# A change to a kernel

A Trainium2 kernel in raw Bass. Each change is traced through the code before it is run; then its result is given, and at the end why.

## The inputs

From the reference program:

~~~python
D_MODEL = 1024
BATCH = 1
SEQ = 256
DEPTH = 1
GRID_W = 64
CTX_LEN = 256
NORM_EPS = 1e-6
N_MOD = 6
NA_HEADS = 16
NA_HEAD_DIM = 64
NA_WIDTH = NA_HEADS * NA_HEAD_DIM
NA_KH = 8
NA_KW = 16
ROPE_BASE = 10000.0
SSD_WIDTH = 2 * D_MODEL
SSD_HEAD_DIM = 64
SSD_HEADS = SSD_WIDTH // SSD_HEAD_DIM
SSD_GROUPS = 4
SSD_STATE = 128
SSD_CONV = 5
SSD_CHUNK = 128
SSD_XBC = SSD_WIDTH + 2 * SSD_GROUPS * SSD_STATE
N_EXPERTS = 16
EXPERT_FF = 2048
EC_CAPACITY_FACTOR = 2
IN_COLS = 3 * NA_WIDTH + SSD_WIDTH + SSD_XBC + 2 * SSD_HEADS + 2 * D_MODEL
DEPTH_2 = 2
HEAD_DIM = 64
A_HEADS = 4
A_VDIM = 2 * HEAD_DIM
B_HEADS = 8
B_BRANCHES = ((128, 1), (512, 4), (2048, 16))
B_BLOCK = 128
C_HEADS = 16
C_Q_RANK = 384
C_KV_RANK = 256
C_NOPE = 64
C_ROPE = 32
C_VDIM = 64
C_SCALE = (C_NOPE + C_ROPE) ** -0.5
IDX_HEADS = 8
IDX_DIM = 64
IDX_ROPE = 32
TOPK_MAX = 256
Q_BLOCK = 128
D_FF = 4 * D_MODEL
PLE_DIM = 256
ROPE_THETA = 10000.0
EPS = 1e-6
N_EVEN = (DEPTH_2 + 1) // 2
F32 = jnp.float32
def setup_inputs(seed=0):
    out = dict(first_inputs(seed))
    for name, value in second_inputs(seed + 1).items():
        if name != "x":
            out[name + "_2"] = value
    return out
def setup_inputs(seed=0):
    import zlib
    import numpy as np
    out = dict(_drawn_inputs(seed))
    spreads = {}
    factors = {'norm_post_ffn': 3.268,
     'na_rpb': 7.136,
     'ssd_d_skip': 4.442,
     'g_cq_2': 2.743,
     'g_ckv_2': 5.435}
    for name, (base, spread) in spreads.items():
        noise = np.random.default_rng([zlib.crc32(name.encode()), seed]).standard_normal(out[name].shape)
        drawn = base * np.exp(spread * noise) if base else spread * noise
        out[name] = jnp.asarray(drawn.astype(out[name].dtype))
    for name, factor in factors.items():
        out[name] = (out[name] * factor).astype(out[name].dtype)
    return out
~~~

## The kernel

This version passes the check below. Parts that the changes do not touch are left out, as marked.

~~~python
from contextlib import ExitStack
import numpy as np
import concourse.bass as bass
from concourse import mybir
F32 = mybir.dt.float32
F32R = mybir.dt.float32r
ALU = mybir.AluOpType
ACT = mybir.ActivationFunctionType
AX = mybir.AxisListType
P = 128
L = 256
TT = L // P
D = 1024
KT = D // P
EPS = 1e-6
NEG = -1e30
# ... lines 17 to 21 left out
SSD_W, SSD_HEADS, SSD_G, SSD_N, CONV = 2048, 32, 4, 128, 5
GB = SSD_W // SSD_G // P
# ... lines 24 to 26 left out
C_HEADS, CQ, CKV, CROPE, CNOPE = 16, 384, 256, 32, 64
# ... lines 28 to 92 left out
def layouts(v):
# ... lines 94 to 105 left out
    pc = [col(a["b_ada"][0])] + [col(a["norm_" + n][0]) for n in ("pre_mix", "post_mix", "pre_ffn", "post_ffn")]
# ... lines 107 to 122 left out
    bias = np.where(ok[None], a["na_rpb"][0][:, dr, dc], f(NEG)).astype(f)
# ... lines 124 to 144 left out
def build(nc, d, out):
    es = ExitStack()
    with es:
        def sb(name, shape, dt=F32):
            return es.enter_context(nc.sbuf_tensor(name, shape, dt))
        def sem(name):
            return es.enter_context(nc.semaphore(name))
# ... lines 152 to 161 left out
        hT_lo = nc.alloc_sbuf_tensor_at("hT_lo", [P, KT, 2 * L], F32R, offset=late_at)
# ... lines 163 to 171 left out
        mod = sb("mod", [P, 48])
        modc = sb("modc", [P, 16])
        mul1 = sb("mul1", [P, 2, KT])
# ... lines 175 to 180 left out
        bank = [es.enter_context(nc.psum_tensor(f"bank{i}", [P, 512], F32)) for i in range(8)]
# ... lines 182 to 187 left out
        def pc(name, i, n=1):
            return pcol[:, PCOL[name] + i:PCOL[name] + i + n]
        ident, ones = cm("ident"), cm("ones")
# ... lines 191 to 203 left out
        consts_in = sem("consts_in")
        tables_in = sem("tables_in")
        x_in = sem("x_in")
        slot_full = [sem(f"slot_full{i}") for i in range(SLOTS)]
        chunk_used = sem("chunk_used")
        stage_end = sem("stage_end")
        eps_ready = sem("eps_ready")
        gemm_ready, gemm_freed = sem("gemm_ready"), sem("gemm_freed")
        rows_ready = sem("rows_ready")
        dve_step, act_step, pool_step = sem("dve_step"), sem("act_step"), sem("pool_step")
        grow_in, grow_loaded = sem("grow_in"), sem("grow_loaded")
        sT_ready, ada_ready, ada_copied, ada_cols, ada_done = (sem(n) for n in (
# ... lines 216 to 223 stand in the diff
            "raw_ready", "swap_ready", "swap_freed", "rope_done"))
        bias_in = [sem(f"bias_in{i}") for i in range(3)]
        att_scores, att_biased, att_exp, att_probs, att_turned, att_copied, att_out, att_stored = (sem(n) for n in (
            "att_scores", "att_biased", "att_exp", "att_probs", "att_turned", "att_copied", "att_out", "att_stored"))
        counts = {}
        def stepper(eng, s):
            def link(ins):
                counts[id(s)] = counts.get(id(s), 0) + 1
                ins.then_inc(s, 1)
                eng.wait_ge(s, counts[id(s)])
            return link
        barriers = {}
        def end_stage(eng, who):
            barriers[who] = barriers.get(who, 0) + 1
            eng.drain().then_inc(stage_end, 1)
            eng.wait_ge(stage_end, 4 * barriers[who])
        ADA_AFTER = {"q0": (("ada4", 1),), "k0": (("ada5", 1),), "v0": (("ada6", 1), ("ada7", 1)),
                     "q1": (("ada8", 1),), "k1": (("ada9", 1),), "v1": (("ada10", 1), ("ada11", 1))}
        GROUP, groups = {}, 0
        for name, n in ([(n, c) for h in (0, 1) for t in "qkv" for n, c in ((f"{t}{h}", 4),) + ADA_AFTER[f"{t}{h}"]] + [("dt", 1)]
                        + [(f"{t}{g}", n) for g in range(SSD_G) for t, n in (("xs", 4), ("bc", 2), ("z", 4))]
                        + [("gates", 16), ("na", 8), ("ssd", 8)]
                        + [("aq", 4), ("ak", 4), ("av", 2), ("bq", 4), ("bk", 4), ("bv", 2), ("up0", 32), ("ple0", 8)]
# ... lines 247 to 276 left out
        for h in (0, 1):
            for i, t in enumerate("qkv"):
# ... lines 279 to 347 left out
        hi_made, lo_made = sem("hi_made"), sem("lo_made")
# ... lines 349 to 352 left out
        def split_upper(act, name):
            c = CHUNK[name]
            act.wait_ge(slot_full[c % SLOTS], slot_count(c))
            act.copy(halves_of(name, ring_parts)[1], halves_of(name, ring)[0]).then_inc(hi_made, 1)
        def split_lower(pool, name):
            lo, hi = halves_of(name, ring_parts)
            pool.wait_ge(hi_made, SPLIT.index(name) + 1)
            pool.tensor_tensor(lo, halves_of(name, ring)[0], hi, ALU.subtract).then_inc(lo_made, 1)
        def split_after(split, eng, name):
            later = NAME_OF.get(CHUNK[name] + 3)
            if later in SPLIT:
                split(eng, later)
# ... lines 365 to 380 left out
        def feat_groups(pe, name, blocks, rows, t0, t1, first, n_groups):
            for i in range(n_groups):
                n, block = first + i, blocks + i
                w = split_chunk(pe, name if name in CHUNK else f"{name}_{block // 2}")
                c = block % 2 * P
                if n >= 4:
                    pe.wait_ge(gemm_freed, n - 3)
                for k in range(KT):
                    last = product3(pe, bank[n % 4][:, 0:t1 - t0], [x[:, k, c:c + P] for x in w], [x[:, k, t0:t1] for x in rows],
                                    k == 0, k == KT - 1)
                last.then_inc(gemm_ready, 1)
        def token_groups(pe, name, rows, tiles, first):
            for u in range(2):
                w = split_chunk(pe, f"{name}_{u}")
                for i in range(tiles):
# ... lines 396 to 398 left out
                    for k in range(4):
                        last = product3(pe, bank[n % 4][:, :], [x[:, 4 * u + k, i * P:(i + 1) * P] for x in rows], [x[:, k, :] for x in w],
# ... lines 401 to 405 left out
        def feat_groups_whole(pe, name, blocks, act, t0, t1, first, n_groups):
# ... lines 407 to 409 left out
            for i in range(n_groups):
# ... lines 411 to 413 left out
                for k in range(kt):
                    last = pe.matmul(bank[n % 4][:, 0:t1 - t0], w[:, k, (blocks + i) * P:(blocks + i + 1) * P],
                                     act[:, k, t0:t1], start=k == 0, stop=k == kt - 1)
# ... lines 417 to 450 left out
        def first_norm_act(act, src, junk):
            link = stepper(act, act_step)
            n = len(src)
            for i, s in enumerate(src):
                act.activation(junk[i], s, ACT.Square, accum_out=small[:, i:i + 1]).then_inc(sq_done, 1)
            nrm["act"][0] += n
            act.wait_ge(sq_done, nrm["act"][0])
            act.activation(small[:, 8:8 + n], small[:, 0:n], ACT.Sqrt, bias=epsc[:, :], scale=1.0 / D).then_inc(std_done, 1)
        def first_norm_dve(dve, src, xn):
# ... lines 460 to 462 left out
            dve.wait_ge(std_done, nrm["dve"][0])
            link(dve.reciprocal(small[:, 16:16 + n], small[:, 8:8 + n]))
            for i, s in enumerate(src):
                dve.tensor_scalar(xn[i], s, small[:, 16 + i:17 + i], None, ALU.mult).then_inc(xn_done, 1)
        def first_turn_pe(pe, xn):
            n = len(xn)
            nrm["pe"][0] += n
            pe.wait_ge(xn_done, nrm["pe"][0])
            for k in range(KT):
# ... lines 472 to 480 stand in the diff
        x_halves = [[xres[:, t, 512 * h:512 * h + 512] for h in range(2)] for t in range(TT)]
        hn = work[:, 0:KT * L].rearrange("p (k l) -> p k l", k=KT)
        hn_hi = parts_in_work("hn_hi", [P, KT, L], 0)
        xnm = work[:, KT * L:KT * L + TT * D].rearrange("p (t n) -> p t n", t=TT)
        AFTER_N = KT * L + TT * D
        hn_lo = parts_in_work("hn_lo", [P, KT, L], AFTER_N)
        def root_of_rows(act, halves, junk, c, done):
            link = stepper(act, act_step)
            for h, (ready, n, src) in enumerate(halves):
                act.wait_ge(ready, n)
                link(act.activation(junk[h], src, ACT.Square, accum_out=small[:, c + h:c + h + 1]))
                if h == 0:
                    link(act.activation(small[:, c + 2:c + 3], small[:, c:c + 1], ACT.Identity, bias=epsc[:, :], scale=1.0 / D))
            act.activation(small[:, c + 3:c + 4], small[:, c + 1:c + 2], ACT.Sqrt, bias=small[:, c + 2:c + 3], scale=1.0 / D).then_inc(done, 1)
# ... lines 495 to 504 left out
        def turn_tile(pe, end, t):
# ... lines 506 to 511 left out
            for j in range(2):
                for k in range(4):
                    last = pe.transpose(bank[2 * t + j][:, k * P:(k + 1) * P], src[:, (4 * j + k) * P:(4 * j + k + 1) * P], ident)
                last.then_inc(turn_ready, 1)
        def turned_tile(dve, end, t, mul=None, add=None, parts=False):
            link = stepper(dve, dve_step)
            for j in range(2):
# ... lines 519 to 523 left out
                elif add is None:
# ... lines 525 to 528 left out
                    link(dve.tensor_tensor(hn_hi[:, 4 * j:4 * j + 4, t * P:(t + 1) * P], src, m, ALU.mult))
                    for k in range(4):
                        i = 4 * j + k
                        dve.scalar_tensor_tensor(hn_lo[:, i, t * P:(t + 1) * P], src[:, k, :], mul[:, i:i + 1],
                                                 hn_hi[:, i, t * P:(t + 1) * P], ALU.mult, ALU.subtract)
                else:
                    for k in range(4):
                        i = 4 * j + k
                        dve.tensor_scalar(dst[:, k, :], src[:, k, :], mul[:, i:i + 1], add[:, i:i + 1], ALU.mult, ALU.add)
# ... lines 538 to 543 left out
        def close_dve(dve, end, tmp, mul=None, add=None, parts=False):
            link = stepper(dve, dve_step)
            for t in range(TT):
# ... lines 547 to 549 left out
                for h in range(2):
# ... lines 551 to 553 left out
                    dve.tensor_tensor(x, x, tmp[:, 2 * t + h, :], ALU.add).then_inc(x_done, 1)
                if end in NORMED:
                    norm_dve(dve, end, t)
                turned_tile(dve, end, t, mul, add, parts)
# ... lines 558 to 560 left out
        hT_hi = parts_in_work("hT_hi", [P, KT, 2 * L], 0)
        hT = hT_hi, hT_lo
        h_whole = r1.take(KT, 2 * L)
        xn1 = r1.take(4, D)
        x_early = r1.take(TT, D)
        ctx_in = r1.take(TT, D)
# ... lines 567 to 572 stand in the diff
            act.dma_start(ctx_in, d["ctx"].rearrange("(t p) n -> p t n", p=P)).then_inc(x_in, 16)
            act.wait_ge(consts_in, 16 * N_CONSTS)
            act.wait_ge(pads_ready, 1)
            act.activation(sT[:, :, 0:2], cc, ACT.Silu).then_inc(sT_ready, 1)
            act.wait_ge(x_in, 32)
# ... lines 578 to 593 stand in the diff
            for k in range(KT):
                j = k % 4
                last = pe.matmul(b[32 * j:32 * j + 32, :], sT[:, k, :], w[:, k, :], start=k < 4, stop=k >= 4, tile_position=(0, 32 * j))
            return last
        def ada_turn(pe, first, n, rows, b):
            for i in range(4 * n):
                last = pe.matmul(b[:, 2 * i:2 * i + 2], rows[:, i // 4, (i % 4) * P:(i % 4 + 1) * P], pick[:, :], start=True, stop=True)
# ... lines 601 to 608 left out
        def ada_dve(dve):
# ... lines 610 to 613 left out
            p4 = ident.rearrange("p (j i) -> p i j", i=32)
            link(dve.tensor_reduce(pick[:, :], p4[:, 0:2, :], AX.X, ALU.add))
# ... lines 616 to 618 left out
                dve.wait_ge(ada_ready, i + 1)
                dve.tensor_copy(ada_rows[:, i, :], bank[i][:, :]).then_inc(ada_copied, 1)
            dve.wait_ge(ada_cols, 1)
            n = 4 * ADA_FIRST
            cols = bank[4][:, 0:2 * n].rearrange("p (b i) -> p i b", i=2)
# ... lines 624 to 639 stand in the diff
        def ada_rest_dve(dve):
            link = stepper(dve, dve_step)
            dve.wait_ge(ada_cols, 2)
            n0 = 4 * ADA_FIRST
            cols = bank[7][:, 0:2 * (48 - n0)].rearrange("p (b i) -> p i b", i=2)
            link(dve.tensor_tensor(mod[:, n0:48], cols[:, 0, :], pc("b_ada", n0, 48 - n0), ALU.add))
            link(dve.scalar_tensor_tensor(mul2[:, :], mod[:, 32:40], 1.0, pc("pre_ffn", 0, 8), ALU.add, ALU.mult))
            link(dve.tensor_tensor(gain[:, 0, :], mod[:, 16:24], pc("post_mix", 0, 8), ALU.mult))
            link(dve.tensor_tensor(gain[:, 1, :], mod[:, 40:48], pc("post_ffn", 0, 8), ALU.mult))
        pick = sb("pick", [P, 2])
        def grow_dve_in(dve, i, gdiag):
            for k in range(KT):
                dve.tensor_scalar(gdiag[:, k, :], ident, gain[:, i, k:k + 1], None, ALU.mult).then_inc(gdiag_ready, 1)
# ... lines 653 to 664 left out
        def rope_act(act, group, extra=None):
# ... lines 666 to 670 left out
            if extra is not None:
                dst, src = extra
                link = stepper(act, act_step)
                link(act.copy(dst, src))
            act.copy(raw[:, n % 2, :], bank[group % 4][:, 0:L]).then_inc(gemm_freed, 1)
        def rope_pe(pe, group, swap):
            n = rope_n["pe"]
            rope_n["pe"] += 1
            pe.wait_ge(gemm_freed, group + 1)
# ... lines 680 to 685 stand in the diff
            rope_n["dve"] += 1
            dve.wait_ge(swap_ready, n + 1)
            if n:
                dve.wait_ge(rope_done, n)
            link(dve.tensor_tensor(rp[:, 0, :], raw[:, n % 2, :], cos, ALU.mult))
            dve.tensor_tensor(rp[:, 1, :], bank[4 + n % 2][:, 0:L], sin, ALU.mult).then_inc(swap_freed, 1)
            dve.wait_ge(swap_freed, n + 1)
            for i, (dst, p0, p1) in enumerate(outs):
                ins = dve.tensor_tensor(dst, rp[p0:p1, 0, :], rp[p0:p1, 1, :], ALU.add)
                if i < len(outs) - 1:
                    link(ins)
            ins.then_inc(rope_done, 1)
# ... lines 698 to 700 left out
        class Attention:
            def __init__(self, units, parts, width, bias, scale, s, pr, turned, turned_banks):
                self.units, self.parts, self.width, self.bias = units, parts, width, bias
                self.scale, self.s, self.pr, self.turned, self.turned_banks = scale, s, pr, turned, turned_banks
# ... lines 705 to 710 left out
        def att_pe(pe, A, scores, value, between={}):
            n = A.units * A.parts
            for step in range(n + AHEAD + 2):
                if step in between:
                    between[step](pe)
# ... lines 716 to 720 left out
                if 0 <= i < n and i % A.parts == A.parts - 1:
# ... lines 722 to 726 left out
                    for k in range(A.width(u) // P):
                        last = pe.transpose(A.turned_bank(u)[:, k * P:(k + 1) * P], A.pr[:, u % AHEAD, k * P:(k + 1) * P], ident)
# ... lines 729 to 732 left out
        def att_dve(dve, A, after, lam_of=None):
            link = stepper(dve, dve_step)
            n = A.units * A.parts
            for step in range(n + AHEAD + 4):
                i = step
                if i < n:
# ... lines 739 to 745 left out
                    link(dve.tensor_tensor_reduce(out=A.s[:, i % AHEAD, 0:w], in0=bank[i % AHEAD][:, 0:w], in1=A.bias(u), scale=1.0,
                                                  scalar=-3e38, op0=ALU.add, op1=ALU.max, accum_out=st[:, 0:1]))
                    dve.tensor_scalar(st[:, 1:2], st[:, 0:1], -A.scale, None, ALU.mult).then_inc(att_biased, 1)
                i = step - 1
                if 0 <= i < n:
# ... lines 751 to 761 left out
                    else:
                        link(dve.tensor_tensor(st[:, 3:4], st[:, 3:4], lam_of[0], ALU.mult))
                        dve.scalar_tensor_tensor(pr, e, st[:, 3:4], lam_of[1][:, 0:w], ALU.mult, ALU.add).then_inc(att_probs, 1)
# ... lines 765 to 767 left out
        def att_act(act, A, turned_free, between={}):
            n = A.units * A.parts
            for step in range(n + AHEAD):
                if step in between:
                    between[step](act)
                i = step
                if i < n:
# ... lines 775 to 778 left out
                    act.activation(s, s, ACT.Exp, bias=st[:, 1:2], scale=A.scale, accum_out=st[:, 2:3]).then_inc(att_exp, 1)
                i = step - AHEAD
                if 0 <= i < n and i % A.parts == A.parts - 1:
# ... lines 782 to 785 left out
                    act.copy(A.turned(u), A.turned_bank(u)[:, 0:k * P].rearrange("p (k q) -> p k q", q=P)).then_inc(att_copied, 1)
# ... lines 787 to 822 left out
        zero_ready = sem("zero_ready")
        NA = []
        for hf in (0, 1):
# ... lines 826 to 832 left out
            A.hooks = head_values(A, v_na, PT_na, 8, False, counted["values"], lambda blk, hf=hf: oT[:, 4 * hf + blk, :])
            NA.append(A)
        def na_proj_pe(pe, hf):
            def ada_sets(t):
                for name, _ in ADA_AFTER[f"{t}{hf}"]:
# ... lines 838 to 851 stand in the diff
            def ada_sets(t):
                for name, _ in ADA_AFTER[f"{t}{hf}"]:
                    n = GROUP[name]
                    act.wait_ge(gemm_ready, n + 1)
                    act.copy(ada_more[:, int(name[3:]) - ADA_FIRST, :], bank[n % 4][:, :]).then_inc(gemm_freed, 1)
            for b in range(4):
                rope_act(act, GROUP[f"q{hf}"] + b)
                if b % 2:
                    split_after(split_upper, act, f"q{hf}_{b // 2}")
            ada_sets("q")
            for b in range(4):
                g = GROUP[f"k{hf}"] + b
                rope_act(act, g, (kT[:, b, L:2 * L], bank[g % 4][:, L:2 * L]))
                if b % 2:
                    split_after(split_upper, act, f"k{hf}_{b // 2}")
            ada_sets("k")
            for i in range(4):
                g = GROUP[f"v{hf}"] + i
                act.wait_ge(gemm_ready, g + 1)
                act.copy(v_na[:, i, :], bank[g % 4][:, :]).then_inc(gemm_freed, 1)
            ada_sets("v")
        def na_proj_pool(pool, hf):
            for t in "qk":
                for u in range(2):
                    split_after(split_lower, pool, f"{t}{hf}_{u}")
        def next_splits(hf):
            return [n for n in (NAME_OF[CHUNK[f"v{hf}_0"] + i] for i in range(3, 7)) if n in SPLIT]
        def na_splits_act(hf):
            def split(name):
                return lambda act: split_upper(act, name)
            return {6 + 3 * i: split(name) for i, name in enumerate(next_splits(hf))}
# ... lines 883 to 935 left out
        (dt_abs, dt_exp, dt_one, dt_ln, dt_ready, acs_ready, acs_done, at_ready, wct_done, at_done, negA_done, ctxw_done,
         sums_out) = (sem(n) for n in (
            "dt_abs", "dt_exp", "dt_one", "dt_ln", "dt_ready", "acs_ready", "acs_done", "at_ready", "wct_done", "at_done",
            "negA_done", "ctxw_done", "sums_out"))
        (pad_zero, conv_done, conv_silu, xt_ready, xt_done, xw_done, h0_ready, h0_done, yoff_ready, yoff_done, cb_ready,
         cb_done, seg_added, seg_exp, seg_done, y_ready, y_gated, y_sq, y_tot, y_std, y_norm) = (sem(n) for n in (
# ... lines 942 to 944 left out
        seg_added_b = sem("seg_added_b")
        abc_in = [sem(f"abc_in{i}") for i in range(2)]
# ... lines 947 to 949 left out
        def x_block(pe, g, b):
            name, i, t1 = ((f"xs{g}", b, 2 * L), (f"b{g}", 0, 2 * L), (f"c{g}", 0, L))[max(0, b - GB + 1)]
# ... lines 952 to 994 left out
        def dt_dve(dve):
# ... lines 996 to 1001 left out
            dve.tensor_tensor(x, ps, heads[:, 64:128].unsqueeze(1).broadcast_to([P, 4, 64]), ALU.add).then_inc(gemm_freed, 1)
# ... lines 1003 to 1005 left out
            dve.tensor_scalar(u, e, 1.0, None, ALU.add).then_inc(dt_one, 1)
# ... lines 1007 to 1028 left out
        def add_decays(eng, n, dr, done):
            eng.wait_ge(abc_in[n % 2], 16 * (n // 2 + 1))
            if n >= EMS:
                eng.wait_ge(y_ready, n - EMS + 1)
            for s, c0, c1, l0 in TILES_OF[dr]:
                c = 32 * dr + n
                eng.tensor_scalar(Em[:, n % EMS, c0:c1, :].rearrange("p c l -> p (c l)"), abc[:, n % 2, dr, l0:l0 + (c1 - c0) * P],
                                  nacs[:, s, c:c + 1], 0.0, ALU.add, ALU.min).then_inc(done, 1)
# ... lines 1037 to 1149 left out
        def ssd_act(act):
# ... lines 1151 to 1154 left out
            def take_block(g, b):
# ... lines 1156 to 1162 left out
                act.copy(cin[:, m % 2, 0:s, 2:L + 2], bank[n % 4][:, 0:s * L].rearrange("p (s l) -> p s l", s=s)).then_inc(gemm_freed, 1)
# ... lines 1164 to 1170 left out
            def squares(g):
# ... lines 1172 to 1180 left out
                act.activation(rstd, squares_bank(g)[:, 0:L], ACT.Sqrt, bias=epsc[:, :], scale=1.0 / (GB * P)).then_inc(y_std, 1)
            dt_act(act)
            split_after(split_upper, act, "dt")
            for g in range(SSD_G + 1):
                for i in range(GH):
# ... lines 1186 to 1196 left out
                    if g == SSD_G:
                        n = GROUP["gates"] + i
                        act.wait_ge(gemm_ready, n + 1)
                        act.copy(gT[:, i, :], bank[n % 4][:, 0:L]).then_inc(gemm_freed, 1)
# ... lines 1201 to 1222 left out
                act.copy(bst, bank[6][:, 0:2 * P].rearrange("p (t n) -> p t n", t=TT)).then_inc(xt_done, 1)
                gate(2)
                for dr in range(2):
                    act.wait_ge(h0_ready, 2 * g + dr + 1)
                    act.copy(h0[:, dr, :], bank[6 + dr][:, :]).then_inc(h0_done, 1)
# ... lines 1228 to 1230 left out
        def ssd_dve(dve):
# ... lines 1232 to 1235 left out
            def convolve(g, b):
# ... lines 1237 to 1243 left out
                for k in range(1, CONV):
                    ins = dve.scalar_tensor_tensor(c, x[:, :, k:k + L], pc("conv_w", m * CONV + k), c, ALU.mult, ALU.add)
                    if k < CONV - 1:
                        link(ins)
                ins.then_inc(conv_done, 1)
# ... lines 1249 to 1256 left out
            def normalise(g):
                dve.wait_ge(y_std, g + 1)
                link(dve.reciprocal(rstd, rstd))
                for nb in range(GB * g, GB * g + GB):
                    dve.scalar_tensor_tensor(yT[:, nb, :], yT[:, nb, :], pc("ssd_norm", nb), rstd, ALU.mult, ALU.mult).then_inc(y_norm, 1)
# ... lines 1262 to 1264 left out
            for g in range(SSD_G + 1):
# ... lines 1266 to 1284 left out
                if g < SSD_G:
                    for i in range(4):
# ... lines 1287 to 1295 left out
                        for dr in range(2):
                            h = slice(32 * dr + GH * g, 32 * dr + GH * g + GH)
                            if i < 2:
                                ins = dve.tensor_tensor(per_head(xdt[:, dr, i, :]), src, spread(dtv[:, i, h]), ALU.mult)
                                if dr == 0:
                                    link(ins)
                            else:
                                ins = dve.tensor_tensor(per_head(xw[:, dr, i - 2, :]), src, spread(wctx[:, i - 2, h]), ALU.mult)
                                ins.then_inc(xw_done, 1)
                        if i >= 2:
                            dve.wait_ge(xw_done, 4 * g + 2 * (i - 1))
                            ins = dve.drain()
                        ins.then_inc(xt_done, 1)
# ... lines 1309 to 1319 left out
                if g < SSD_G:
                    for i in range(2):
                        add_decays(dve, GH * g + i, 0, seg_added)
                    for t in range(TT):
                        dve.wait_ge(yoff_ready, 2 * g + t + 1)
                        for dr in range(2):
                            w = spread(eacs[:, t, 32 * dr + GH * g:32 * dr + GH * g + GH])
                            link(dve.tensor_tensor(per_head(yo2), per_head(bank[4 + 2 * t + dr][:, :]), w, ALU.mult))
                            ins = dve.tensor_tensor(yoff[:, t, :], yoff[:, t, :], yo2, ALU.add)
                            if dr == 0:
                                link(ins)
                        ins.then_inc(yoff_done, 1)
# ... lines 1332 to 1343 left out
        merged = sem("merged")
        o_rounded, o_made, y_rounded, y_made = sem("o_rounded"), sem("o_made"), sem("y_rounded"), sem("y_made")
# ... lines 1346 to 1380 left out
        def merge_act(act):
            act.activation(gT[:, 0:8, :], gT[:, 0:8, :], ACT.Sigmoid)
            for i in range(8, 16):
# ... lines 1384 to 1388 left out
                if i == 9:
                    act.copy(oT_hi[:, :, :], oT).then_inc(o_rounded, 1)
            act.dma_start(xres, d["x"].rearrange("(t p) n -> p t n", p=P)).then_inc(x_in, 16)
            for i in range(2):
                h = slice(8 * i, 8 * i + 8)
                act.copy(yT_hi[:, h, :], yT[:, h, :]).then_inc(y_rounded, 1)
# ... lines 1395 to 1397 left out
        def merge_dve(dve):
# ... lines 1399 to 1401 left out
            dve.tensor_tensor(oT_lo[:, :, :], oT, oT_hi[:, :, :], ALU.subtract).then_inc(o_made, 1)
            for i in range(2):
                h = slice(8 * i, 8 * i + 8)
                dve.wait_ge(y_rounded, i + 1)
                dve.tensor_tensor(yT_lo[:, h, :], yT[:, h, :], yT_hi[:, h, :], ALU.subtract).then_inc(y_made, 1)
# ... lines 1407 to 1412 left out
            for i in range(8):
# ... lines 1414 to 1417 left out
                dve.tensor_tensor(uT[:, i, :], uT[:, i, :], ut[:, i % 2, :], ALU.add).then_inc(merged, 1)
# ... lines 1419 to 1440 left out
        (logits_ready, aff_max, aff_exp, aff_done, affT_ready, place_ready, code_ready, pick_ready, gather_ready, gather_read,
         pgt_ready, pgt_done, pgate_done, zero_pg) = (sem(n) for n in (
             "logits_ready", "aff_max", "aff_exp", "aff_done", "affT_ready", "place_ready", "code_ready", "pick_ready",
             "gather_ready", "gather_read", "pgt_ready", "pgt_done", "pgate_done", "zero_pg"))
        (expert_used, gate_ready, up_ready, down_ready, xg_staged, pg_staged, gate_acted, hid_done, hid_turned, hid_copied,
         yo_done, scattered) = (sem(n) for n in (
             "expert_used", "gate_ready", "up_ready", "down_ready", "xg_staged", "pg_staged", "gate_acted", "hid_done",
             "hid_turned", "hid_copied", "yo_done", "scattered"))
        def route_act(act):
# ... lines 1450 to 1453 left out
            for g in range(8):
                act.wait_ge(pgt_ready, g + 1)
                act.copy(PgT.rearrange("p e l -> p (e l)")[:, 512 * g:512 * g + 512], bank[4 + g % 2][:, :]).then_inc(pgt_done, 1)
# ... lines 1457 to 1487 left out
        def route_dve(dve):
# ... lines 1489 to 1517 left out
            for k in range(KT):
                dve.wait_ge(gather_ready, k + 1)
                dve.tensor_scalar(xgT[:, k, :], bank[k % 2][:, :], mul2[:, k:k + 1], mod[:, 24 + k:25 + k],
                                  ALU.mult, ALU.add).then_inc(gather_read, 1)
# ... lines 1522 to 1583 left out
        def experts_act(act):
            act.sem_inc(gate_acted, 1)
            act.sem_inc(yo_done, 1)
            with act.Fori(0, NE // 2) as i:
                for e2 in range(2):
# ... lines 1589 to 1592 left out
                    act.copy(hidT[:, e2, :], bank[2][:, :]).then_inc(hid_copied, 1)
                    act.wait_ge(down_ready, e + 1)
                    act.copy(yo[:, e2, :], bank[3][:, :]).then_inc(yo_done, 1)
        def experts_dve(dve):
# ... lines 1597 to 1599 left out
            dve.sem_inc(scattered, 2)
# ... lines 1601 to 1612 left out
        tab_in, pT_in = sem("tab_in"), sem("pT_in")
        hid_squared, hid_rounded, hid_made = sem("hid_squared"), sem("hid_rounded"), sem("hid_made")
# ... lines 1615 to 1624 left out
        def mlp_pe(pe, l):
            rows = hn_hi, hn_lo
# ... lines 1627 to 1661 left out
        def mlp_act(act, l):
            units = units_of(l)
            split_upper(act, units[SPLIT_EARLY])
            for i in range(UPS):
                split_upper(act, units[i + SPLIT_EARLY + 1])
                for b in range(2):
# ... lines 1668 to 1673 left out
                    if m >= 1:
                        act.wait_ge(hid_squared, 32 * l + m)
                        act.copy(hid_hi[:, m - 1, :], hid_sq[:, (m - 1) % 2, :]).then_inc(hid_rounded, 1)
            act.wait_ge(hid_squared, 32 * l + 32)
            act.copy(hid_hi[:, 31, :], hid_sq[:, 1, :]).then_inc(hid_rounded, 1)
# ... lines 1679 to 1681 left out
        def mlp_dve(dve, l):
            for m in range(33):
# ... lines 1684 to 1688 left out
                if m >= 1:
                    dve.wait_ge(hid_rounded, 32 * l + m)
                    dve.wait_ge(hid_squared, 32 * l + m)
                    dve.tensor_tensor(hid_lo[:, m - 1, :], hid_sq[:, (m - 1) % 2, :], hid_hi[:, m - 1, :], ALU.subtract).then_inc(hid_made, 1)
            dve.wait_ge(grow_loaded, 16 * (2 * l + 2))
            close_dve(dve, MLP + 3 * l, tmpm)
        def mlp_pool(pool, l):
            for u in units_of(l)[SPLIT_EARLY:]:
                split_lower(pool, u)
# ... lines 1698 to 1700 left out
        def split_early_pool(pool, l):
            for u in units_of(l)[:SPLIT_EARLY]:
                split_lower(pool, u)
# ... lines 1704 to 1742 left out
        def ple_dve(dve, l):
            for t in range(TT):
                for h in range(2):
# ... lines 1746 to 1751 left out
                    dve.tensor_tensor(x, x, gterm[:, h, :], ALU.add).then_inc(x_done, 1)
                dve.wait_ge(x_done, 4 * (PLE + 3 * l) + 2 * t + 2)
            if l == 0:
                for t in range(TT):
                    norm_dve(dve, PLE, t)
                    turned_tile(dve, PLE, t, pc("mix_pre2", 8, 8))
# ... lines 1758 to 1769 left out
        lam_sum, lam_exp, av_ready, av_stored, sub_sum, sub_std, sub_done, sub_ready, sub_out = (sem(n) for n in (
# ... lines 1771 to 1773 left out
            return masks[:, m, 0:P] if qt == 0 else masks[:, m, P:3 * P]
        AA = Attention(8, 2, causal_w, lambda u: mask_of(0, u % 2), 1.0, s_ab, pr_ab, lambda u: PT_a[:, u % 2, 0:u % 2 + 1, :], (3, 6))
        AB = Attention(16, 1, causal_w, lambda u: mask_of(1, u % 2), 1.0, s_ab, pr_ab,
                       lambda u: PT_b[:, (u // 2) % 2, 0:u % 2 + 1, (u % 2) * P:(u % 2 + 1) * P], (3, 6))
        AB.hooks = head_values(AB, v_ab["b"], PT_b, 8, True, counted["values"], lambda blk: obT[:, 4 + blk, :])
# ... lines 1779 to 1789 stand in the diff
                split_after(split, eng, name)
        def ab_proj_pool(pool):
            for t in "ab":
                for m in "qkv":
                    for u in range(2):
                        ab_split(split_lower, pool, f"{t}{m}_{u}")
        def ab_proj_act(act):
            for t in "ab":
# ... lines 1798 to 1802 left out
                for i in range(TT):
                    n = GROUP[t + "v"] + i
                    act.wait_ge(gemm_ready, n + 1)
                    act.copy(v_ab[t][:, i, :], bank[n % 4][:, :]).then_inc(gemm_freed, 1)
# ... lines 1807 to 1810 left out
        def ab_proj_dve(dve):
# ... lines 1812 to 1814 left out
            dve.wait_ge(tab_in, 16)
# ... lines 1816 to 1822 left out
            for i in range(2):
                dve.tensor_tensor_reduce(out=oA[:, i, 0:HD], in0=hv[:, 2 * i, :], in1=hv[:, 2 * i + 1, :], scale=1.0, scalar=0.0,
                                         op0=ALU.mult, op1=ALU.add, accum_out=lam[:, i:i + 1]).then_inc(lam_sum, 1)
            dve.wait_ge(lam_exp, 1)
            link(dve.tensor_tensor(lam[:, 4:5], lam[:, 2:3], lam[:, 3:4], ALU.subtract))
            link(dve.tensor_scalar(lam[:, 5:6], lam[:, 4:5], -1.0, -LAM_INIT, ALU.mult, ALU.add))
        def ab_att_pe(pe):
# ... lines 1830 to 1845 left out
            for h in range(A_HEADS):
                for qt in range(TT):
                    last = pe.transpose(bank[6 + h % 2][:, (h // 2 * TT + qt) * P:(h // 2 * TT + qt + 1) * P], oA[:, 2 * h + qt, :], ident)
# ... lines 1849 to 1860 left out
        def ab_att_act(act):
# ... lines 1862 to 1866 left out
            act.activation(sub[:, 1, :], sub[:, 0, :], ACT.Sqrt, bias=epsc[:, :], scale=1.0 / P).then_inc(sub_std, 1)
# ... lines 1868 to 1870 left out
        def ab_att_dve(dve):
# ... lines 1872 to 1878 left out
            dve.tensor_reduce(sub[:, 0, :], oA2, AX.X, ALU.add).then_inc(sub_sum, 1)
# ... lines 1880 to 1884 left out
            for h in range(A_HEADS):
                dve.tensor_scalar(obT[:, h, :], bank[6 + h % 2][:, h // 2 * L:h // 2 * L + L], pc("sub", 0), None, ALU.mult).then_inc(sub_out, 1)
# ... lines 1887 to 1913 left out
        (c_copied, c_sq, c_std, c_norm, c_rot, ct_ready, ct_out, ix_ready, ix_relu, ix_added) = (sem(n) for n in (
# ... lines 1915 to 1963 left out
        def c_act(act):
            link = stepper(act, act_step)
            for i in range(4):
# ... lines 1967 to 1970 left out
                act.copy(cct[:, t, 512 * c:512 * c + w], bank[n % 4][:, 0:w]).then_inc(gemm_freed, 1)
# ... lines 1972 to 1976 left out
            act.activation(stc[:, 4:6], stc[:, 0:2], ACT.Sqrt, bias=epsc[:, :], scale=1.0 / CQ).then_inc(c_std, 1)
            act.activation(stc[:, 6:8], stc[:, 2:4], ACT.Sqrt, bias=epsc[:, :], scale=1.0 / CKV).then_inc(c_std, 1)
            act.wait_ge(gemm_freed, GROUP["uk"])
            for b in range(C_HEADS // 2):
# ... lines 1981 to 1983 left out
                act.copy(k_c[64:128, 2 * b + 1, :], bank[n % 4][64:128, 0:L]).then_inc(gemm_freed, 1)
# ... lines 1985 to 1990 left out
            for i in range(4):
# ... lines 1992 to 1994 left out
                act.copy(v_c[:, t, 512 * h:512 * h + 512], bank[n % 4][:, :]).then_inc(gemm_freed, 1)
# ... lines 1996 to 1998 left out
        def c_dve(dve):
# ... lines 2000 to 2006 left out
            def turned_block(i):
                b = bank[6 + i % 2]
                dve.wait_ge(ct_ready, i + 1)
                if i < 3:
                    ins = dve.tensor_scalar(cqT[:, i, :], b[:, 0:L], pc("cq", i), None, ALU.mult)
                elif i < 5:
                    ins = dve.tensor_scalar(ckvT[:, i - 3, :], b[:, 0:L], pc("ckv", i - 3), None, ALU.mult)
                elif i == 5:
                    for odd in range(2):
                        p = slice(64 - 64 * odd, 128 - 64 * odd)
                        ins = dve.tensor_copy(k_c[p, odd:C_HEADS:2, :], b[p, 0:L].unsqueeze(1).broadcast_to([64, C_HEADS // 2, L]))
                        if not odd:
                            link(ins)
                else:
                    ins = dve.tensor_copy(kiT, b[:, 0:L])
                ins.then_inc(ct_out, 1)
# ... lines 2023 to 2039 left out
            dve.wait_ge(tab_in, 32)
# ... lines 2041 to 2050 left out
            for qt in range(TT):
                w = causal_w(qt)
                a, m = acc[:, qt, 0:w], mask_of(0, qt)
                for h in range(IDX_HEADS):
                    n = IDX_HEADS * qt + h
                    dve.wait_ge(ix_relu, n + 1)
                    dve.scalar_tensor_tensor(a, relu[:, n % 2, 0:w], wi[:, qt, h:h + 1], m if h == 0 else a, ALU.mult, ALU.add).then_inc(ix_added, 1)
# ... lines 2058 to 2070 left out
        out_in = sem("out_in")
# ... lines 2072 to 2187 left out
        def _(dve):
# ... lines 2189 to 2205 left out
            for l in range(2):
                if l == 0:
                    close_dve(dve, EXPERTS, tmp5, pc("mix_pre2", 0, 8), parts=True)
# ... lines 2209 to 2216 left out
                end_stage(dve, "dve")
                ple_dve(dve, l)
                end_stage(dve, "dve")
        @block.gpsimd
        def _(pool):
# ... lines 2222 to 2227 stand in the diff
                na_bias_pool(pool, hf, 3, 8)
                for name in next_splits(hf):
                    split_lower(pool, name)
                end_stage(pool, "pool")
            ssd_pool(pool)
# ... lines 2233 to 2235 left out
            pool.dma_start(tab, d["tab"][:, 4:8, :]).then_inc(tab_in, 16)
            end_stage(pool, "pool")
            for l in range(2):
                if l == 0:
                    for name in ("aq_0", "aq_1", "ak_0"):
                        split_lower(pool, name)
# ... lines 2242 to 2247 left out
                    pool.dma_start(tab[:, 0:3, :], d["tab"][:, 8:11, :]).then_inc(tab_in, 16)
# ... lines 2249 to 2267 left out
~~~

## The check

Each version is built for the chip and then run in the instruction-level simulator with its race detector on. The run must end, and the outputs must be finite and agree with the reference within bounds. A version can fail by a data race, a semaphore race, a deadlock, NaN or inf, wrong values, a read of memory that it has not written, or a refusal by the build. The simulator fills memory that was never written with NaN and refuses most reads of bytes that still belong to an earlier tile.

## Change 1, to the kernel above

~~~diff
--- before.py
+++ after.py
@@ -216,8 +216,7 @@
             "sT_ready", "ada_ready", "ada_copied", "ada_cols", "ada_done"))
         pads_ready = sem("pads_ready")
         gdiag_ready, grow_ready = sem("gdiag_ready"), sem("grow_ready")
-        sq_done, std_done, xn_done, tr_ready, tr_freed = (sem(n) for n in (
-            "sq_done", "std_done", "xn_done", "tr_ready", "tr_freed"))
+        sq_done, std_done, xn_done, tr_ready = (sem(n) for n in ("sq_done", "std_done", "xn_done", "tr_ready"))
         post_std, x_done, norm_std, norm_done, turn_ready = (sem(n) for n in (
             "post_std", "x_done", "norm_std", "norm_done", "turn_ready"))
         raw_ready, swap_ready, swap_freed, rope_done = (sem(n) for n in (
@@ -472,9 +471,10 @@
                 g = nrm["pe"][1]
                 nrm["pe"][1] += 1
                 if g >= 2:
-                    pe.wait_ge(tr_freed, g - 1)
+                    pe.wait_ge(whole_made, 2 * g - 2)
+                    pe.wait_ge(upper_made, 2 * g - 2)
                 for i in range(n):
-                    last = pe.transpose(bank[g % 2][:, i * P:(i + 1) * P], xn[i][:, k * P:(k + 1) * P], ident)
+                    last = pe.transpose(bank[2 * (g % 2) + i // TT][:, i % TT * P:(i % TT + 1) * P], xn[i][:, k * P:(k + 1) * P], ident)
                 last.then_inc(tr_ready, 1)
         MERGE, EXPERTS, ATTENTION, MLP, PLE, LATENT = range(6)
         POSTED, NORMED = [0, 1, 2, 3, 5, 6], [0, 1, 2, 4, 5]
@@ -567,6 +567,7 @@
         cc = r1.take(KT, 2)
         ada_rows = r1.take(ADA_FIRST, 512)
         whole_made, upper_made = sem("whole_made"), sem("upper_made")
+        mul1_ready = sem("mul1_ready")
         x_tiles = [x_early[:, t, :] for t in range(TT)] + [ctx_in[:, t, :] for t in range(TT)]
         def ada_act(act):
             act.dma_start(x_early, d["x"].rearrange("(t p) n -> p t n", p=P)).then_inc(x_in, 16)
@@ -578,16 +579,23 @@
             act.wait_ge(eps_ready, 1)
             first_norm_act(act, x_tiles, [xn1[:, i, :] for i in range(4)])
             split_after(split_upper, act, "ada1")
+            act.wait_ge(mul1_ready, 1)
+            for k in range(KT):
+                act.wait_ge(tr_ready, k + 1)
+                for i, m in ((1, modc), (0, mod)):
+                    if i == 0:
+                        act.wait_ge(whole_made, 2 * k + 1)
+                    act.activation(hT_hi[:, k, i * L:(i + 1) * L], bank[2 * (k % 2) + i][:, 0:L], ACT.Identity,
+                                   bias=m[:, k:k + 1], scale=mul1[:, i, k:k + 1]).then_inc(upper_made, 1)
             split_after(split_upper, act, "ada2")
-            for k in range(KT):
-                act.wait_ge(whole_made, k + 1)
-                act.copy(hT_hi[:, k, :], h_whole[:, k, :]).then_inc(upper_made, 1)
+        def lower_rows(eng, k):
+            eng.wait_ge(upper_made, 2 * k + 2)
+            eng.wait_ge(whole_made, 2 * k + 2)
+            eng.tensor_tensor(hT_lo[:, k, :], h_whole[:, k, :], hT_hi[:, k, :], ALU.subtract)
         def ada_pool(pool):
             split_after(split_lower, pool, "ada1")
-            split_after(split_lower, pool, "ada2")
-            for k in range(KT):
-                pool.wait_ge(upper_made, k + 1)
-                pool.tensor_tensor(hT_lo[:, k, :], h_whole[:, k, :], hT_hi[:, k, :], ALU.subtract)
+            for k in range(0, KT, 2):
+                lower_rows(pool, k)
         def ada_set(pe, i, b):
             wait_chunk(pe, f"ada{i}")
             w = slot(f"ada{i}")
@@ -624,16 +632,20 @@
             link(dve.tensor_tensor(mod[:, 0:n], cols[:, 0, :], pc("b_ada", 0, n), ALU.add))
             link(dve.tensor_tensor(modc[:, :], cols[:, 1, :], pc("b_ada", 0, n), ALU.add))
             link(dve.scalar_tensor_tensor(mul1[:, 0, :], mod[:, 8:16], 1.0, pc("pre_mix", 0, 8), ALU.add, ALU.mult))
-            link(dve.scalar_tensor_tensor(mul1[:, 1, :], modc[:, 8:16], 1.0, pc("pre_mix", 0, 8), ALU.add, ALU.mult))
+            dve.scalar_tensor_tensor(mul1[:, 1, :], modc[:, 8:16], 1.0, pc("pre_mix", 0, 8), ALU.add, ALU.mult).then_inc(mul1_ready, 1)
+            dve.wait_ge(mul1_ready, 1)
             for k in range(KT):
                 g = nrm["dve"][1]
                 nrm["dve"][1] += 1
                 dve.wait_ge(tr_ready, g + 1)
-                link(dve.tensor_scalar(h_whole[:, k, 0:L], bank[g % 2][:, 0:L], mul1[:, 0, k:k + 1], mod[:, k:k + 1], ALU.mult, ALU.add))
-                link(dve.tensor_scalar(h_whole[:, k, L:2 * L], bank[g % 2][:, L:2 * L], mul1[:, 1, k:k + 1], modc[:, k:k + 1],
-                                       ALU.mult, ALU.add))
-                dve.sem_inc(tr_freed, 1)
-                dve.sem_inc(whole_made, 1)
+                for i, m in enumerate((mod, modc)):
+                    if i == 1:
+                        dve.wait_ge(upper_made, 2 * k + 1)
+                    dve.tensor_scalar(h_whole[:, k, i * L:(i + 1) * L], bank[2 * (k % 2) + i][:, 0:L], mul1[:, i, k:k + 1],
+                                      m[:, k:k + 1], ALU.mult, ALU.add).then_inc(whole_made, 1)
+                if k >= 2 and k % 2 == 0:
+                    lower_rows(dve, k - 1)
+            lower_rows(dve, KT - 1)
         def ada_rest_pe(pe):
             pe.wait_ge(gemm_freed, GROUP["ada11"] + 1)
             ada_turn(pe, ADA_FIRST, 12 - ADA_FIRST, ada_more, bank[7])
@@ -680,6 +692,14 @@
             if n >= 2:
                 pe.wait_ge(swap_freed, n - 1)
             pe.matmul(bank[4 + n % 2][:, 0:L], cm(swap), raw[:, n % 2, :], start=True, stop=True).then_inc(swap_ready, 1)
+        def roped_groups(pe, name, rows, t1, swap, between):
+            n = GROUP[name]
+            for b in range(4):
+                feat_groups(pe, name, b, rows, 0, t1, n + b, 1)
+                if b:
+                    rope_pe(pe, n + b - 1, swap)
+            between()
+            rope_pe(pe, n + 3, swap)
         def rope_dve(dve, cos, sin, outs):
             link = stepper(dve, dve_step)
             n = rope_n["dve"]
@@ -838,14 +858,8 @@
                     n = GROUP[name]
                     pe.wait_ge(gemm_freed, n - 3)
                     ada_set(pe, int(name[3:]), bank[n % 4]).then_inc(gemm_ready, 1)
-            feat_groups(pe, f"q{hf}", 0, hT, 0, L, GROUP[f"q{hf}"], 4)
-            ada_sets("q")
-            for b in range(4):
-                rope_pe(pe, GROUP[f"q{hf}"] + b, "swap16")
-            feat_groups(pe, f"k{hf}", 0, hT, 0, 2 * L, GROUP[f"k{hf}"], 4)
-            ada_sets("k")
-            for b in range(4):
-                rope_pe(pe, GROUP[f"k{hf}"] + b, "swap16")
+            for t, t1 in (("q", L), ("k", 2 * L)):
+                roped_groups(pe, f"{t}{hf}", hT, t1, "swap16", lambda: ada_sets(t))
             token_groups(pe, f"v{hf}", hT, 4, GROUP[f"v{hf}"])
             ada_sets("v")
         def na_proj_act(act, hf):
@@ -1779,11 +1793,7 @@
         def ab_proj_pe(pe):
             for t in "ab":
                 for m in "qk":
-                    feat_groups(pe, t + m, 0, (hn_hi, hn_lo), 0, L, GROUP[t + m], 4)
-                    if t + m == "aq":
-                        pe.wait_ge(tab_in, 16)
-                    for b in range(4):
-                        rope_pe(pe, GROUP[t + m] + b, "swap32")
+                    roped_groups(pe, t + m, (hn_hi, hn_lo), L, "swap32", lambda: None)
                 token_groups(pe, t + "v", (hn_hi, hn_lo), TT, GROUP[t + "v"])
         def ab_split(split, eng, name):
             if CHUNK[name] + 3 <= CHUNK["bv_1"]:
@@ -2222,6 +2232,8 @@
             ada_pool(pool)
             end_stage(pool, "pool")
             for hf in range(2):
+                if hf == 0:
+                    split_after(split_lower, pool, "ada2")
                 na_bias_pool(pool, hf, 0, 3)
                 na_proj_pool(pool, hf)
                 end_stage(pool, "pool")
~~~

### Trace

Step 1. Hunks, in order.
- Semaphores: `tr_freed` goes.
- `first_turn_pe`: the turned blocks go to `bank[2 * (g % 2) + i // TT]`, banks 0 to 3 instead of 0 and 1; it waits on `whole_made` and `upper_made`.
- `mul1_ready` is new.
- `ada_act`: `hT_hi` is computed by ScalarE straight from PSUM; the "ada2" split moves behind it.
- `lower_rows` is new: Pool takes even k, VectorE odd k of `hT_lo`.
- `ada_dve`: `h_whole` in two halves, one `whole_made` each.
- `roped_groups` is new, used in `na_proj_pe` and `ab_proj_pe`; the `tab_in` wait on PE goes.
- Pool main: the "ada2" lower split moves into the next stage, hf 0.

Step 2. Are banks 2 and 3 free when the turns start? `ada_set` results sit in banks 0 to 3, and VectorE copies them with `dve.tensor_copy(ada_rows[:, i, :], bank[i][:, :])`. PE's order is in left-out lines. The old code still fixes it: turn g = 2 waited for `tr_freed`, which VectorE raised only after `dve.wait_ge(ada_cols, 1)`, so `ada_turn` had to precede `first_turn_pe`. `ada_turn` reads all four `ada_rows`, hence follows all four copies. The new banks are therefore already evacuated, and bank 4 holds the columns apart.

Step 3. Shapes of the turn. Inputs i = 0, 1 (x) go to bank 0 or 2, columns 0 to 255; i = 2, 3 (context) go to bank 1 or 3, columns 0 to 255. The readers take `bank[2 * (k % 2) + i][:, 0:L]`, L = 256. For k = 3: banks 2 and 3. These match. `last.then_inc(tr_ready, 1)` on the last transpose covers the rest, since the Trainium skill's TensorE page has matmuls completing in program order.

Step 4. Can ScalarE and VectorE meet in one bank? The PSUM page makes even two reads of one bank and quadrant an error. At k = 0 VectorE reads bank 0 while ScalarE reads bank 1. ScalarE then waits `whole_made` >= 1 before bank 0, and VectorE waits `upper_made` >= 1 before bank 1. At k = 3 the numbers are 7 and 7; at k = 7, 15 and 15. Each count comes from a single engine, on the reading instruction itself, so the swap is ordered. There is no cycle, since the first read of each engine waits only for `tr_ready`.

Step 5. PE reuse: g = 2 overwrites banks 0 and 1 after both counts are at least 2, i.e. both halves of k = 0. g = 7 needs 12, all of k = 5, the last user of that pair. g = 3 needs 4, both halves of k = 1, which ask only for turn 1. The banks are free in time.

Step 6. Operands of the new activation. `mul1`, `mod` and `modc` are VectorE writes; all but the last are linked, and the last carries `mul1_ready`. VectorE waits for it itself, and ScalarE does through `act.wait_ge(mul1_ready, 1)`. `scale` and `bias` are `[P, 1]` pointers, which ScalarE accepts. `m[:, k:k + 1]` with k < 8 is the shift part in both. Does ScalarE waiting there block what VectorE needs? `split_after(..., "ada1")` precedes it and `first_norm_act` is done; `ada_set` uses the unsplit `slot`, so it does not need the ada2 split. No cycle shows.

Step 7. `lower_rows`. VectorE runs k = 1, 3, 5 after trips 2, 4, 6, then 7; Pool runs 0, 2, 4, 6. All eight rows are written once. For row 1: `upper_made` >= 4 and `whole_made` >= 4. ScalarE's fourth increment needs `whole_made` >= 3, long reached. The self-wait on `whole_made` covers VectorE reading its own result. Both inputs start at partition 0 in SBUF, so the different-quadrant trouble is absent. Neither engine signals, but `end_stage` has each drain before raising `stage_end`, and the readers come after that barrier.

Step 8. Value: `hT_hi` rounds ScalarE's fused result, while `h_whole` is VectorE's multiply then add. The low part is the difference of the two stored arrays, so a last-bit disagreement is absorbed in it. All of `hT_hi` is written: both 256-column halves for each k.

Step 9. The ada2 lower split, one stage later. `split_lower` waits `hi_made` at its index in `SPLIT`; Pool's order stays ada1's chunk, ada2's chunk, then q0's. ScalarE's upper split is still in the first stage. PE gets the chunk only in the second stage, where Pool does this split first. Does the first stage's barrier depend on it? No printed line there needs that low half. Release of the ring slot lies in left-out lines, but the split order is unchanged.

Step 10. `roped_groups`, hf 0, q: PE issues f0, f1, r0, f2, r1, f3, r2, ada4, r3. r0 waits `gemm_freed` >= 1, ScalarE's copy of group 0. r2 waits `swap_freed` for rope 0, which VectorE raises after r0's matmul. Group f2 writes bank 2 while ScalarE reads bank 0 or 1. ada4 (group 4) waits `gemm_freed` >= 1 and reuses bank 0, already copied. ScalarE's copy of group 3 into `raw[:, 1, :]` can depend at most on rope 1, which precedes f3. The exact waits at the top of `rope_act` are left out; every earlier swap is nonetheless already issued. The lambda uses `t` at once, inside the same trip, so late binding is harmless.

Step 11. `feat_groups` is now called with `blocks = b`, `n_groups = 1`: `block // 2` gives chunks 0, 0, 1, 1 and `c` gives 0, 128, 0, 128, as before. For k, `t1` = 512 fills one bank, and ScalarE's extra copy precedes its `gemm_freed`. These agree.

Step 12. Removed `pe.wait_ge(tab_in, 16)` before the first "swap32" rope. Does PE read `tab`? `rope_pe` reads `cm(swap)` and `raw`; `cm` is also the source of `ident` and `ones`, constants of which `ident` is in use from the first stage. `cos` and `sin` are read by VectorE, and `ab_proj_dve` keeps `dve.wait_ge(tab_in, 16)`. `cm`'s definition is left out, so a swap32 held in `tab` cannot be excluded, but no printed line places it there.

Step 13. Semaphore total: one out, one in. No new SBUF or PSUM tensor is added.

Step 14. Weighing. The riskiest new access is the pair of engines reading the same turned banks; `dve.wait_ge(upper_made, 2 * k + 1)` with its mirror on ScalarE closes it. The dropped `tab_in` wait is the residual doubt, a possible race only if swap32 is in `tab`. The forecast is that the version should pass.

Verdict before the run: it passes the check (chance of passing: 78 in 100).

### Result

The version passed the check.

## Why change 1 passed

A near version failed with a data race:

~~~text
PsumBankConflict: PSUM bank conflict (core 0): Activation READ(bank0) and the earlier DVE READ(bank0) both use PSUM bank 0, partitions 0-31, and nothing orders them: the earlier instruction is DVE instruction #17 and engine Activation is only synchronized with DVE instructions through #16.
[cut]
~~~

From that version to this one:

~~~diff
--- before.py
+++ after.py
@@ -472,8 +472,8 @@
                 nrm["pe"][1] += 1
                 if g >= 2:
-                    pe.wait_ge(whole_made, g - 1)
-                    pe.wait_ge(upper_made, g - 1)
+                    pe.wait_ge(whole_made, 2 * g - 2)
+                    pe.wait_ge(upper_made, 2 * g - 2)
                 for i in range(n):
-                    last = pe.transpose(bank[g % 2][:, i * P:(i + 1) * P], xn[i][:, k * P:(k + 1) * P], ident)
+                    last = pe.transpose(bank[2 * (g % 2) + i // TT][:, i % TT * P:(i % TT + 1) * P], xn[i][:, k * P:(k + 1) * P], ident)
                 last.then_inc(tr_ready, 1)
         MERGE, EXPERTS, ATTENTION, MLP, PLE, LATENT = range(6)
@@ -583,12 +583,13 @@
             for k in range(KT):
                 act.wait_ge(tr_ready, k + 1)
-                for i, m in enumerate((mod, modc)):
-                    ins = act.activation(hT_hi[:, k, i * L:(i + 1) * L], bank[k % 2][:, i * L:(i + 1) * L], ACT.Identity,
-                                         bias=m[:, k:k + 1], scale=mul1[:, i, k:k + 1])
-                ins.then_inc(upper_made, 1)
+                for i, m in ((1, modc), (0, mod)):
+                    if i == 0:
+                        act.wait_ge(whole_made, 2 * k + 1)
+                    act.activation(hT_hi[:, k, i * L:(i + 1) * L], bank[2 * (k % 2) + i][:, 0:L], ACT.Identity,
+                                   bias=m[:, k:k + 1], scale=mul1[:, i, k:k + 1]).then_inc(upper_made, 1)
             split_after(split_upper, act, "ada2")
         def lower_rows(eng, k):
-            eng.wait_ge(upper_made, k + 1)
-            eng.wait_ge(whole_made, k + 1)
+            eng.wait_ge(upper_made, 2 * k + 2)
+            eng.wait_ge(whole_made, 2 * k + 2)
             eng.tensor_tensor(hT_lo[:, k, :], h_whole[:, k, :], hT_hi[:, k, :], ALU.subtract)
         def ada_pool(pool):
@@ -639,7 +640,8 @@
                 dve.wait_ge(tr_ready, g + 1)
                 for i, m in enumerate((mod, modc)):
-                    ins = dve.tensor_scalar(h_whole[:, k, i * L:(i + 1) * L], bank[g % 2][:, i * L:(i + 1) * L], mul1[:, i, k:k + 1],
-                                            m[:, k:k + 1], ALU.mult, ALU.add)
-                ins.then_inc(whole_made, 1)
+                    if i == 1:
+                        dve.wait_ge(upper_made, 2 * k + 1)
+                    dve.tensor_scalar(h_whole[:, k, i * L:(i + 1) * L], bank[2 * (k % 2) + i][:, 0:L], mul1[:, i, k:k + 1],
+                                      m[:, k:k + 1], ALU.mult, ALU.add).then_inc(whole_made, 1)
                 if k >= 2 and k % 2 == 0:
                     lower_rows(dve, k - 1)
~~~

The weakest point is that ScalarE and VectorE now both read each turned block from PSUM. The PSUM page of the Trainium skill makes two engines in one bank and quadrant a collision, reads against reads included, and the message applies the same rule.

In the near version both engines waited only for `tr_ready`. They then read `bank[k % 2]` and `bank[g % 2]`, in one order and in the same bank. The message reports Activation READ of bank0 against DVE READ of bank0, ordered only through #16. DVE #17 is likely the first `h_whole` `tensor_scalar`.

Here x lies in bank `2 * (k % 2)` and context in the next. VectorE starts with x, ScalarE with context, and they cross over only on each other's count: `act.wait_ge(whole_made, 2 * k + 1)` and `dve.wait_ge(upper_made, 2 * k + 1)`. For k = 0 both values are 1, for k = 7 both are 15. Each is met by the other engine's first read of that trip, which needs only `tr_ready`, so no cycle arises. PE rewrites a pair only after `2 * g - 2` on both counts: 2 at g = 2, the two reads per engine of k = 0.

The trace in hindsight. The forecast was right. Step 4 decided it: it named the read-read rule and showed the cross-over with 1, 7 and 15, which recount correctly. Step 5's 2, 4 and 12 also hold. One clause of step 10 is too strong: by its own list r2 follows f3, so not every earlier swap is already issued when group 3 can be copied. It is harmless, since r2 waits only for the copies through group 2 and for `swap_freed` >= 1. Step 2 inferred PE's order from the old `tr_freed` wait, because the calling lines are not printed. Steps 9, 10 and 12 also leaned on left-out lines. The pass settles for the simulator the doubt over the dropped `tab_in` wait, and over the later ada2 split; a chip was not run.

To carry over. When a change makes ScalarE and VectorE both read one PSUM result, check that their accesses to each bank and quadrant are ordered by waits, even though both only read, and that the crossed waits are met by reads which need nothing from the other engine in that trip.
